# A change to a kernel

A Trainium2 kernel in raw Bass. Each change is traced through the code before it is run; then its result is given, and at the end why.

## The inputs

From the reference program:

~~~python
D_MODEL = 1024
BATCH = 1
SEQ = 512
DEPTH = 2
N_MIXERS = 2
N_ATTN_LAYERS = (DEPTH + 1) // 2
N_POOL_LAYERS = DEPTH // 2
N_HEADS = 8
HEAD_DIM = D_MODEL // N_HEADS // 2
V_DIM = 2 * HEAD_DIM
ATTN_SCALE = HEAD_DIM ** -0.5
Q_BLOCK = 128
POOL_WINDOWS = (2, 4, 8, 16)
N_POOL_GROUPS = len(POOL_WINDOWS)
POOL_GROUP_DIM = D_MODEL // N_POOL_GROUPS
D_FF = 2816
CONV_WIDTH = 3
PLE_DIM = 256
RMS_EPS = 1e-6
kernel_name = "hybrid_diffattn_multipool_convglu_ple"
_drawn_inputs = setup_inputs
def setup_inputs(seed: int = 0) -> dict:
    key = jax.random.key(seed)
    ks = jax.random.split(key, 24)
    f32 = jnp.float32
    def nrm(k, shape, scale):
        return jax.random.normal(k, shape, f32) * scale
    def gain(k, shape):
        return 1.0 + 0.05 * jax.random.normal(k, shape, f32)
    return {
        "x": nrm(ks[0], (BATCH, SEQ, D_MODEL), 1.0),
        "p": nrm(ks[1], (DEPTH, BATCH, SEQ, PLE_DIM), 1.0),
        "mix_norm_g": gain(ks[2], (DEPTH, D_MODEL)),
        "w_qkv": nrm(ks[3], (N_ATTN_LAYERS, D_MODEL, 3 * D_MODEL), D_MODEL ** -0.5),
        "lam_q1": nrm(ks[4], (N_ATTN_LAYERS, HEAD_DIM), 0.1),
        "lam_k1": nrm(ks[5], (N_ATTN_LAYERS, HEAD_DIM), 0.1),
        "lam_q2": nrm(ks[6], (N_ATTN_LAYERS, HEAD_DIM), 0.1),
        "lam_k2": nrm(ks[7], (N_ATTN_LAYERS, HEAD_DIM), 0.1),
        "attn_sub_g": gain(ks[8], (N_ATTN_LAYERS, V_DIM)),
        "w_attn_out": nrm(ks[9], (N_ATTN_LAYERS, N_HEADS * V_DIM, D_MODEL), (N_HEADS * V_DIM) ** -0.5),
        "w_pool": nrm(ks[10], (N_POOL_LAYERS, N_POOL_GROUPS, POOL_GROUP_DIM, POOL_GROUP_DIM), POOL_GROUP_DIM ** -0.5),
        "b_pool": nrm(ks[11], (N_POOL_LAYERS, N_POOL_GROUPS, POOL_GROUP_DIM), 0.02),
        "pool_scale": 0.5 + 0.05 * jax.random.normal(ks[12], (N_POOL_LAYERS, D_MODEL), f32),
        "ffn_norm_g": gain(ks[13], (DEPTH, D_MODEL)),
        "w_up": nrm(ks[14], (DEPTH, D_MODEL, 2 * D_FF), D_MODEL ** -0.5),
        "conv_w": nrm(ks[15], (DEPTH, CONV_WIDTH, 2 * D_FF), CONV_WIDTH ** -0.5),
        "conv_b": nrm(ks[16], (DEPTH, 2 * D_FF), 0.02),
        "w_down": nrm(ks[17], (DEPTH, D_FF, D_MODEL), D_FF ** -0.5),
        "ple_norm_g": gain(ks[18], (DEPTH, D_MODEL)),
        "w_ple_gate": nrm(ks[19], (DEPTH, D_MODEL, D_MODEL), D_MODEL ** -0.5),
        "w_ple_proj": nrm(ks[20], (DEPTH, PLE_DIM, D_MODEL), PLE_DIM ** -0.5),
        "final_norm_g": gain(ks[21], (D_MODEL,)),
    }
def setup_inputs(seed=0):
    import zlib
    import numpy as np
    out = dict(_drawn_inputs(seed))
    spreads = {}
    factors = {'lam_k1': 2.706, 'lam_q2': 2.876, 'b_pool': 8.0, 'conv_b': 3.697, 'ple_norm_g': 6.16}
    for name, (base, spread) in spreads.items():
        noise = np.random.default_rng([zlib.crc32(name.encode()), seed]).standard_normal(out[name].shape)
        drawn = base * np.exp(spread * noise) if base else spread * noise
        out[name] = __import__('jax').numpy.asarray(drawn.astype(out[name].dtype))
    for name, factor in factors.items():
        out[name] = (out[name] * factor).astype(out[name].dtype)
    return out
~~~

## The kernel

This version passes the check below. Parts that the changes do not touch are left out, as marked.

~~~python
import math
from contextlib import ExitStack
import numpy as np
import concourse.bass as bass
from concourse import mybir
F32 = mybir.dt.float32
F32R = mybir.dt.float32r
BF16 = mybir.dt.bfloat16
ALU = mybir.AluOpType
ACT = mybir.ActivationFunctionType
AX_X = mybir.AxisListType.X
P = 128
# ... lines 13 to 29 left out
POOL_KT = D_MODEL // len(POOL_WINDOWS) // P
GROUP = SEQ // P
N_GROUPS = N_HEADS // GROUP
ROW_HEADS = N_HEADS - 1
FFN_PARTS = (8, 8, 6)
SEVEN_PARTS = (0, 1)
SLOTS = 4
WARM_UP = 8
UNIT_BLOCKS = KT
LOOK = 2
PAD = 2
EDGE = max(POOL_WINDOWS)
BAND = P + EDGE
STEPS = ("A11", "S1", "S2", "A12", "S3", "S4", "A22")
RAWS = ("A11", "A12", "A21", "A22")
FREED_BY = {"A11": 4, "A12": 5, "A21": 5, "A22": 7}
QUADS = 2
def plan():
    phases, raws, before, n, r, results = {}, {}, {}, 0, 0, 0
    def add(name, units, blocks, gives, loads=None):
        nonlocal n, r, results
        phases[name], raws[name], before[name] = (n, units, blocks), r, results
        n, r, results = n + units, r + (units if loads is None else loads), results + gives
    add("v", N_GROUPS * KT // 2, KT, 0)
    add("kq", 2 * N_HEADS, KT, 0)
    add("wo", KT, KT, KT)
    add("emb0", 2, KT, 0)
    for layer in range(DEPTH):
# ... lines 58 to 61 left out
        for part, tiles in enumerate(FFN_PARTS):
            add(f"up{layer}{part}", 2 * tiles, KT, 2 * tiles)
            if part in SEVEN_PARTS:
                add(f"down{layer}{part}", QUADS * len(STEPS), KT, QUADS * len(STEPS), QUADS * len(RAWS))
            else:
                add(f"down{layer}{part}", KT, tiles, KT)
        add(f"ple{layer}", KT, KT, 0 if layer else KT)
    return phases, raws, before, n, r
PHASES, RAWS_BEFORE, RESULTS_BEFORE, N_UNITS, N_RAWS = plan()
SEVEN = {f"down{layer}{part}" for layer in range(DEPTH) for part in SEVEN_PARTS}
# ... lines 72 to 80 left out
def raw_slot(r):
    return r % SLOTS
def landed(r, a=0):
    return 16 * (r // SLOTS + 1) + 16 * a
def quad_raw(name, quad, block):
    return RAWS_BEFORE[name] + len(RAWS) * quad + RAWS.index(block)
def raw_freed(r):
    name = next(p for p in reversed(PHASES) if RAWS_BEFORE[p] <= r)
    at = r - RAWS_BEFORE[name]
    if name in SEVEN:
        quad, block = divmod(at, len(RAWS))
        return PHASES[name][0] + len(STEPS) * quad + FREED_BY[RAWS[block]]
# ... lines 93 to 95 left out
def hybrid_trunk(nc, gain_and_x0, xT, pT, weights, final_gain, columns, out, o_rows):
    with ExitStack() as ctx:
# ... lines 98 to 151 left out
        w_raw = [sb(f"w_raw{s}", [P, UNIT_BLOCKS * P], F32) for s in range(SLOTS)]
# ... lines 153 to 159 left out
        w_sum = sb("w_sum", [P, UNIT_BLOCKS * P], F32, product)
# ... lines 161 to 192 left out
        hi_done, lo_done, unit_done, evac_done = sem("hi_done"), sem("lo_done"), sem("unit_done"), sem("evac_done")
# ... lines 194 to 216 left out
        s1_done, s2_done, s3_done, s4_done = sem("s1_done"), sem("s2_done"), sem("s3_done"), sem("s4_done")
# ... lines 218 to 266 left out
        first_sum = small[:, 84:88]
# ... lines 268 to 292 left out
        WO_BANKS = (1, 0, 7, 3)
        WT_BANKS = [(0, 512), (512, 384), (896, 384)]
        def combos_before(name, quad):
            return QUADS * sorted(SEVEN).index(name) + quad
        def nth_seven_tile(layer, part):
            return (layer * len(SEVEN_PARTS) + SEVEN_PARTS.index(part)) * FFN_PARTS[0]
        READS = (("X", 0, 0), ("Z", 1, 1), ("X", 0, 1), ("Y", 0, 0), ("X", 1, 1), ("Z", 0, 1), ("X", 1, 0))
# ... lines 300 to 305 stand in the diff
        @block.sync
        def _(sp):
            def load(r):
                return sp.dma_start(w_raw[raw_slot(r)][:, :], weights[r, :, :])
            for k in range(2):
                half_unit = slice(k * SEQ, (k + 1) * SEQ)
                arrived = raw_in[0] if k else half_in
                sp.dma_start(w_raw[0][:, half_unit], weights[0, :, half_unit]).then_inc(arrived, 16)
# ... lines 314 to 320 left out
            for r in range(SLOTS, N_RAWS):
# ... lines 322 to 324 left out
                sp.wait_ge(lo_done, raw_freed(r - SLOTS))
                load(r).then_inc(raw_in[raw_slot(r)], 16)
# ... lines 327 to 338 left out
        def _(act):
            def split_hi(n, a=0):
                if n >= N_UNITS:
                    return
                if phase_of(n) in SEVEN:
                    return seven_hi(n)
                s, w, r = slot_of(n), blocks_of(n) * P, raw_of(n)
                act.wait_ge(raw_in[raw_slot(r)], landed(r, a))
                if n >= SLOTS:
                    act.wait_ge(unit_done, SLOTS * a + n - SLOTS + 1)
                act.activation(w_hi[s][:, 0:w], w_raw[raw_slot(r)][:, 0:w], ACT.Copy).then_inc(hi_done, 1)
            def seven_hi(n):
                name = phase_of(n)
                quad, at = divmod(n - PHASES[name][0], len(STEPS))
                step, nth = STEPS[at], combos_before(name, quad) + 1
                if step in RAWS:
                    r = quad_raw(name, quad, step)
                    act.wait_ge(raw_in[raw_slot(r)], landed(r))
                    src = w_raw[raw_slot(r)]
                elif step == "S1":
                    act.wait_ge(s1_done, nth)
                    src = w_sum
                elif step == "S2":
                    act.wait_ge(s2_done, nth)
                    src = w_sum
                elif step == "S3":
                    act.wait_ge(s3_done, nth)
                    src = w_raw[raw_slot(quad_raw(name, quad, "A21"))]
                else:
                    act.wait_ge(s4_done, nth)
                    src = w_sum
# ... lines 370 to 391 left out
            act.activation(w_hi[0][:, SEQ:2 * SEQ], w_raw[0][:, SEQ:2 * SEQ], ACT.Copy).then_inc(hi_done, 1)
            x0_high(1)
            x0_square(0)
            for k in range(2, KT):
                x0_high(k)
                if k % 2 == 0:
                    split_hi(k // 2)
# ... lines 399 to 407 left out
            for n in range(4, 7):
                split_hi(n)
# ... lines 410 to 413 left out
            split_hi(7)
# ... lines 415 to 418 left out
            split_hi(8)
            act.wait_ge(lam_sum, 1)
            act.activation(lam_e, bank[1][:, 0:2], ACT.Exp, scale=float(D_MODEL)).then_inc(lam_exp, 1)
            split_hi(9)
# ... lines 423 to 461 left out
            for hd in range(N_HEADS):
                split_hi(FIRST_KQ + 2 * hd + 2)
                k_high(hd)
                if hd == 0:
                    split_hi(FIRST_KQ + 2 * hd + 3)
# ... lines 467 to 469 left out
                if hd:
                    split_hi(FIRST_KQ + 2 * hd + 3)
# ... lines 472 to 479 left out
                if hd == last:
                    split_hi(PHASES["wo"][0] + 2)
                exps(hd)
            split_hi(PHASES["wo"][0] + 3)
            transposed_high(last)
            output_high(last - 1)
            output_square(last, bank[2])
            output_copy(last, bank[2])
            output_rms(last)
# ... lines 489 to 502 stand in the diff
                    split_hi(n, a)
            def residual_tile(name, m, norm, g, dst=x_hi):
                n_sq = KT * norm + m
                act.wait_ge(evac_done, result_of(name, m))
                if g is not None:
                    act.activation(dst[:, m, :], h[:, m, :], ACT.Copy, scale=g).then_inc(xhi_done, 1)
                if n_sq >= 2:
                    act.wait_ge(acc_done, n_sq - 1)
                act.activation(sq[:, n_sq % 2, :], h[:, m, :], ACT.Square).then_inc(sq_done, 1)
            def residual_phase(name, norm, layer, which, look=LOOK, before_last=None):
                for m in range(KT):
                    if m + look < KT + LOOK:
                        split_hi(PHASES[name][0] + m + look)
# ... lines 516 to 527 left out
            def emb_copy(layer, half, n, tiles=range(TT)):
                for m in (half * TT + t for t in tiles):
                    wait_tile(n, m % TT, emb_mm, (2 * layer + half) * (TT - 1))
                    act.activation(emb[:, m, :], bank[4 + m % 3][:, :], ACT.Copy).then_inc(emb_done, 1)
            residual_phase("wo", NORM_FFN0, 0, FFN, look=SLOTS,
                           before_last=lambda: emb_copy(0, 0, PHASES["emb0"][0], range(0, 2)))
            split_hi(PHASES["emb0"][0] + LOOK)
            emb_copy(0, 0, PHASES["emb0"][0], range(2, 4))
            rms_of(NORM_FFN0)
# ... lines 537 to 542 stand in the diff
                    split_hi(PHASES["emb1a"][0] + LOOK)
                    act.wait_ge(icol_done, NORM_MIX1 + 1)
                    def z_high(half, t):
                        wait_tile(PHASES["pool"][0] + half, t, z_mm, half * (TT - 1))
                        act.activation(z_hi[half][:, t, :], z_bank(half * TT + t)[:, :], ACT.Copy,
                                       scale=icol[:, t:t + 1]).then_inc(zhi_done, 1)
                    def pooled_tile(m):
                        residual_tile("pool", m, NORM_FFN1, gain(1, FFN, m))
# ... lines 551 to 556 left out
                    split_hi(PHASES["pool"][0] + LOOK)
                    z_high(1, 0)
                    z_high(1, 1)
                    for m in range(KT):
# ... lines 561 to 563 left out
                        if m in (2, 3):
                            split_hi(PHASES["pool"][0] + m - 1 + LOOK)
                        if 3 <= m < KT - 1:
                            emb_copy(1, 1, PHASES["emb1b"][0], [m - 3])
                    rms_of(NORM_FFN1)
                    split_hi(PHASES["emb1b"][0] + 1 + LOOK)
                    inverse(NORM_FFN1)
                done = 0
# ... lines 572 to 590 stand in the diff
                            if part in SEVEN_PARTS:
                                act.wait_ge(t_done, 2 * a + v + nth_seven_tile(layer, part) + 1)
                                to, src = (slice(B21 * HALF, SHARES * HALF), gt[:, 3 * HALF:]) if v else (
                                    slice(0, B21 * HALF), gt[:, HALF:3 * HALF])
                                act.activation(gs_hi[:, a, to], src, ACT.Copy).then_inc(ghi_done, 1)
# ... lines 596 to 607 stand in the diff
                    norm = (NORM_PLE1 if layer else NORM_PLE0) if part == LAST else None
                    residual_phase(f"down{layer}{part}", norm, layer, PLE)
                    done += tiles
                if layer == DEPTH - 1:
                    break
                name = f"ple{layer}"
                norm = NORM_PLE0
                split_hi(PHASES[name][0] + LOOK)
                rms_of(norm)
                split_hi(PHASES[name][0] + LOOK + 1)
                split_hi(PHASES[name][0] + LOOK + 2)
                inverse(norm)
                for m in range(KT):
                    act.wait_ge(arg_done, KT * layer + m + 1)
                    act.activation(s32[:, :], c32[:, 0, :], ACT.Sigmoid).then_inc(sig_done, 1)
                    if 2 <= m < KT - 1:
                        split_hi(PHASES[name][0] + m + LOOK + 1)
# ... lines 625 to 655 left out
            def first_square(t):
# ... lines 657 to 659 left out
                act.activation(u32[:, 0, 0:SEQ], h_tok[:, t, :], ACT.Square, accum_out=first_sum[:, t:t + 1]).then_inc(first_sq, 1)
# ... lines 661 to 666 left out
            split_hi(TAIL + 2)
            split_hi(TAIL + 3)
            rms_of(NORM_PLE1)
            split_hi(TAIL + 4)
            for m in range(4):
                tokens_copy(m)
            split_hi(TAIL + 5)
            for m in range(4, 8):
                tokens_copy(m)
            split_hi(TAIL + 6)
            table(ACT.Sigmoid)
            act.wait_ge(icol_done, NORM_PLE1 + 1)
            split_hi(TAIL + 7)
# ... lines 680 to 705 left out
        def _(pool):
# ... lines 707 to 744 left out
            for t in range(TT - 1):
                pool.wait_ge(first_sq, t + 1)
                pool.wait_ge(second_sq, t + 1)
                pool.tensor_tensor(token_sum[:, t:t + 1], first_sum[:, t:t + 1], second_sum[:, t:t + 1], ALU.add).then_inc(token_total, 1)
# ... lines 749 to 754 left out
            pool.tensor_tensor(part_sum, first_sum[:, TT - 1:TT], piece_sum, ALU.add).then_inc(last_sq, 1)
        @block.vector
        def _(dve):
            def split_lo(n, a=0):
                if n >= N_UNITS:
                    return
                if phase_of(n) in SEVEN:
                    return seven_lo(n)
                s, w = slot_of(n), blocks_of(n) * P
                dve.wait_ge(hi_done, SLOTS * a + n + 1)
                dve.tensor_tensor(w_lo[s][:, 0:w], w_raw[raw_slot(raw_of(n))][:, 0:w], w_hi[s][:, 0:w].bitcast(F32),
                                  ALU.subtract).then_inc(lo_done, 1)
            def first_sum(name, quad):
                for block in ("A21", "A22"):
                    r = quad_raw(name, quad, block)
                    dve.wait_ge(raw_in[raw_slot(r)], landed(r))
                a21, a22 = (w_raw[raw_slot(quad_raw(name, quad, b))][:, :] for b in ("A21", "A22"))
                n = PHASES[name][0] + len(STEPS) * quad
                if quad:
                    dve.wait_ge(lo_done, n - 1)
                dve.tensor_tensor(w_sum[:, :], a21, a22, ALU.add).then_inc(s1_done, 1)
            def seven_lo(n):
# ... lines 777 to 801 stand in the diff
                b, row, tokens = READS[at]
                first = GROUP * quad + row
                dve.wait_ge(unit_done, n + k + 1)
                if at:
                    dve.wait_ge(evac_done, result_of(name, k - 1))
                dst = h[:, first:first + 3:2, tokens * HALF:(tokens + 1) * HALF]
                dve.tensor_tensor(dst, bank[BANK_OF[quad][b]][:, :].rearrange("p (m c) -> p m c", m=2), dst,
                                  ALU.add).then_inc(evac_done, 1)
            dve.wait_ge(const_done, 3)
            dve.tensor_copy(ones_r[:, :], ones[:, :]).then_inc(ones_done, 1)
            def x_low(norm, m, g, hi=x_hi, lo=x_lo):
                dve.wait_ge(xhi_done, KT * norm + m + 1)
                dve.scalar_tensor_tensor(out=lo[:, m, :], in0=h[:, m, :], scalar=g, in1=hi[:, m, :].bitcast(F32),
                                         op0=ALU.mult, op1=ALU.subtract).then_inc(x_ready, 1)
            def spread(column, parts_sem, before):
# ... lines 817 to 819 left out
                dve.tensor_tensor(lo, column, hi.bitcast(F32), ALU.subtract).then_inc(parts_sem, 1)
# ... lines 821 to 847 left out
            dve.tensor_copy(w_hi[0][:, 0:SEQ], w_raw[0][:, 0:SEQ]).then_inc(half_hi, 1)
            dve.wait_ge(half_hi, 1)
            dve.tensor_tensor(w_lo[0][:, 0:SEQ], w_raw[0][:, 0:SEQ], w_hi[0][:, 0:SEQ].bitcast(F32),
                              ALU.subtract).then_inc(half_lo, 1)
            x0_low(0)
            dve.wait_ge(hi_done, 1)
            dve.tensor_tensor(w_lo[0][:, SEQ:2 * SEQ], w_raw[0][:, SEQ:2 * SEQ], w_hi[0][:, SEQ:2 * SEQ].bitcast(F32),
                              ALU.subtract).then_inc(lo_done, 1)
            x0_low(1)
            sum_squares(NORM_MIX0, 0)
            for k in range(2, KT):
                x0_low(k)
                if k % 2 == 0:
                    split_lo(k // 2)
                sum_squares(NORM_MIX0, k - 1)
            sum_squares(NORM_MIX0, KT - 1)
            def value_low(i):
                dve.wait_ge(vhi_done, i + 1)
                g, t = divmod(i, TT)
                dve.scalar_tensor_tensor(out=v_lo[:, t, g, :], in0=bank[i][:, :], scalar=icol[:, t:t + 1],
                                         in1=v_hi[:, t, g, :].bitcast(F32), op0=ALU.mult, op1=ALU.subtract).then_inc(vlo_done, 1)
# ... lines 869 to 873 left out
            for n in range(4, 7):
                split_lo(n)
# ... lines 876 to 881 left out
            split_lo(7)
            for j in range(DEPTH * PLE_KT):
                dve.wait_ge(pT_hi_done, j + 1)
                dve.tensor_tensor(pT_lo[:, j, :], p_raw[:, j, :], pT_hi[:, j, :].bitcast(F32),
                                  ALU.subtract).then_inc(pT_done, 1)
            split_lo(8)
            dve.wait_ge(lam_exp, 1)
            dve.tensor_tensor(lam, lam_e[:, 0:1], lam_e[:, 1:2], ALU.subtract).then_inc(lam_diff, 1)
            dve.wait_ge(lam_diff, 1)
            dve.tensor_scalar(lam, lam, LAMBDA_INIT, None, ALU.add).then_inc(lam_done, 1)
            split_lo(9)
# ... lines 893 to 899 left out
            def k_low(hd):
                dve.wait_ge(khi_done, hd + 1)
                dve.tensor_tensor(k_lo[:, :], k32, k_hi[:, :].bitcast(F32), ALU.subtract).then_inc(klo_done, 1)
            def q_low(hd):
                dve.wait_ge(qhi_done, hd + 1)
                dve.tensor_tensor(q_lo[:, :], bank[0][:, :], q_hi[:, :].bitcast(F32), ALU.subtract).then_inc(qlo_done, 1)
# ... lines 906 to 921 left out
            def softmax_second(hd):
                for pair in range(2):
                    tiles = slice(2 * pair, 2 * pair + 2)
                    dve.wait_ge(exp_done, 2 * TT * hd + TT * (pair + 1))
                    dve.reciprocal(rsum[:, tiles], sums_of[1][:, tiles]).then_inc(rsum_done, 1)
                    dve.wait_ge(rsum_done, 2 * hd + pair + 1)
                    dve.scalar_tensor_tensor(out=ratio[:, tiles], in0=sums_of[0][:, tiles], scalar=lam, in1=rsum[:, tiles],
                                             op0=ALU.mult, op1=ALU.mult).then_inc(ratio_done, 1)
                    dve.wait_ge(ratio_done, 2 * hd + pair + 1)
                    for qt in (2 * pair, 2 * pair + 1):
                        at, w = key_off(qt), (qt + 1) * P
                        dve.scalar_tensor_tensor(out=probs[:, 0, at:at + w], in0=probs[:, 1, at:at + w],
                                                 scalar=ratio[:, qt:qt + 1], in1=probs[:, 0, at:at + w],
                                                 op0=ALU.mult, op1=ALU.subtract).then_inc(w_done, 1)
                    if pair == 0 and hd:
                        split_lo(PHASES["wo"][0] + 2 if hd == last else FIRST_KQ + 2 * hd + 3)
                dve.scalar_tensor_tensor(out=oeps[hd % 2], in0=sums_of[0], scalar=EPS, in1=sums_of[0],
                                         op0=ALU.mult, op1=ALU.mult).then_inc(oeps_done, 1)
            def transposed_low(hp):
                for b, (at, w) in enumerate(WT_BANKS):
                    dve.wait_ge(wthi_done, 3 * hp + b + 1)
                    dve.tensor_tensor(wT_lo[:, at:at + w], bank[2 + b][:, 0:w], wT_hi[:, at:at + w].bitcast(F32),
                                      ALU.subtract).then_inc(wtlo_done, 1)
# ... lines 945 to 951 left out
            def output_inverse(hp):
                nth = hp - ROW_HEADS
                dve.wait_ge(orms_done, nth + 1)
                dve.reciprocal(oicol, orms_col).then_inc(oicol_done, 1)
                dve.wait_ge(oicol_done, nth + 1)
                hi, lo = col_parts[:, 0:TT], col_parts[:, TT:2 * TT]
                dve.tensor_copy(hi, oicol).then_inc(oparts_done, 1)
                dve.wait_ge(oparts_done, 2 * nth + 1)
                diagonal(0, hi).then_inc(odiag_done, 1)
                dve.tensor_tensor(lo, oicol, hi.bitcast(F32), ALU.subtract).then_inc(oparts_done, 1)
                dve.wait_ge(oparts_done, 2 * nth + 2)
# ... lines 963 to 975 left out
            def output_low(hp):
                dve.wait_ge(ohi_done, hp + 1)
                dve.tensor_tensor(oT_lo[:, hp, :], o32[hp % 2][:, :], oT_hi[:, hp, :].bitcast(F32), ALU.subtract).then_inc(olo_done, 1)
# ... lines 979 to 982 left out
            for hd in range(N_HEADS):
                if hd != 1:
                    split_lo(FIRST_KQ + 2 * hd + 2)
                k_rows(hd)
                k_low(hd)
                if hd == 0:
                    split_lo(FIRST_KQ + 3)
# ... lines 990 to 992 left out
                if hd == 1:
                    split_lo(FIRST_KQ + 2 * hd + 2)
                if hd >= 2:
                    output_norm(hd - 2)
                if hd == last:
                    split_lo(FIRST_KQ + 2 * hd + 3)
# ... lines 999 to 1005 left out
            split_lo(PHASES["wo"][0] + 3)
# ... lines 1007 to 1014 left out
            def residual_phase(name, norm, layer, which, look=LOOK):
                for m in range(KT):
                    n = PHASES[name][0] + m
                    if m + look < KT + LOOK and look < SLOTS:
                        split_lo(n + look)
                    dve.wait_ge(unit_done, n + 1)
                    residual_add(m, bank[WO_BANKS[m % SLOTS] if name == "wo" else m % SLOTS][:, :])
                    if m + look < KT + LOOK and look == SLOTS:
                        split_lo(n + look)
                    if norm is not None and m > 0:
                        x_low(norm, m - 1, gain(layer, which, m - 1))
                        sum_squares(norm, m - 1)
                if norm is not None:
                    x_low(norm, KT - 1, gain(layer, which, KT - 1))
# ... lines 1029 to 1042 stand in the diff
                    split_lo(n, a)
            residual_phase("wo", NORM_FFN0, 0, FFN, look=SLOTS)
# ... lines 1045 to 1050 stand in the diff
                    inverse(NORM_MIX1)
                    def z_low(half, t):
                        i = half * TT + t
                        dve.wait_ge(zhi_done, i + 1)
                        dve.scalar_tensor_tensor(out=z_lo[half][:, t, :], in0=z_bank(i)[:, :],
                                                 scalar=icol[:, t:t + 1], in1=z_hi[half][:, t, :].bitcast(F32),
                                                 op0=ALU.mult, op1=ALU.subtract).then_inc(zlo_done, 1)
                    def add_pooled(m):
# ... lines 1059 to 1065 left out
                    split_lo(PHASES["emb1a"][0] + LOOK)
                    for t in range(TT):
                        z_low(0, t)
                    split_lo(PHASES["pool"][0] + LOOK)
                    z_low(1, 0)
                    for m in range(KT):
# ... lines 1072 to 1074 left out
                        if m == 3:
                            split_lo(PHASES["pool"][0] + 1 + LOOK)
# ... lines 1077 to 1079 left out
                    split_lo(PHASES["pool"][0] + 2 + LOOK)
                    inverse(NORM_FFN1)
                    split_lo(PHASES["emb1b"][0] + 1 + LOOK)
                    dve.wait_ge(inv_done, spread_of[NORM_FFN1])
                dve.memset(u32[:, :, 0:PAD], 0.0).then_inc(pad_zero, 1)
                dve.wait_ge(pad_zero, layer + 1)
                done = 0
# ... lines 1087 to 1093 stand in the diff
                            for c in range(2):
                                n = PHASES[name][0] + 2 * v + c
# ... lines 1096 to 1103 stand in the diff
                                    scalar=tap(layer, 1, j + c * FT), in1=c32[:, c, :],
                                    op0=ALU.mult, op1=ALU.add).then_inc(conv1_done, 1)
                                dve.wait_ge(conv1_done, 2 * pair + c + 1)
                                dve.scalar_tensor_tensor(
                                    out=c32[:, c, :], in0=u32[:, c, PAD - 2:PAD - 2 + SEQ],
                                    scalar=tap(layer, 0, j + c * FT), in1=c32[:, c, :],
                                    op0=ALU.mult, op1=ALU.add).then_inc(conv_done, 1)
                            if part in SEVEN_PARTS:
                                seven_shares(a, v, layer, part, pair)
                                continue
                            dve.wait_ge(silu_done, pair + 1)
                            dve.wait_ge(conv_done, 2 * pair + 2)
                            dve.tensor_tensor(g32[:, :], s32[:, :], c32[:, 1, :], ALU.mult).then_inc(gmul_done, 1)
                            dve.wait_ge(ghi_done, pair + 1)
                            dve.tensor_tensor(g_lo[:, 2 * a + v, :], g32[:, :], g_hi[:, 2 * a + v, :].bitcast(F32),
                                              ALU.subtract).then_inc(glo_done, 1)
                    def seven_shares(a, v, layer, part, pair):
                        down = f"down{layer}{part}"
# ... lines 1122 to 1128 stand in the diff
                            dve.tensor_tensor(gt[:, 0:HALF], s32[:, HALF:], c32[:, 1, HALF:], ALU.mult).then_inc(gmul_half, 1)
                            dve.tensor_tensor(gt[:, HALF:SEQ], s32[:, 0:HALF], c32[:, 1, 0:HALF], ALU.mult).then_inc(gmul_done, 1)
                            dve.wait_ge(gmul_half, nth + 1)
                            dve.wait_ge(gmul_done, pair + 1)
                            dve.tensor_tensor(gt[:, SEQ:3 * HALF], gt[:, 0:HALF], gt[:, HALF:SEQ], ALU.subtract).then_inc(t_done, 1)
                            src, to = gt[:, HALF:3 * HALF], slice(0, B21 * HALF)
                        else:
                            dve.tensor_tensor(gt[:, 3 * HALF:5 * HALF], s32[:, :], c32[:, 1, :], ALU.mult).then_inc(gmul_done, 1)
                            dve.wait_ge(gmul_done, pair + 1)
                            dve.tensor_tensor(gt[:, 5 * HALF:7 * HALF].rearrange("p (x c) -> p x c", x=2),
                                              gt[:, 4 * HALF:5 * HALF].rearrange("p (o c) -> p o c", o=1).broadcast_to((P, 2, HALF)),
                                              gt[:, 0:4 * HALF].rearrange("p (x c) -> p x c", x=2)[:, :, 0:HALF],
                                              ALU.subtract).then_inc(pair_t, 1)
                            dve.wait_ge(pair_t, nth + 1)
                            dve.tensor_tensor(gt[:, 7 * HALF:], gt[:, 3 * HALF:4 * HALF], gt[:, 6 * HALF:7 * HALF],
# ... lines 1144 to 1160 stand in the diff
                    residual_phase(f"down{layer}{part}", norm, layer, PLE)
                    done += tiles
                if layer == DEPTH - 1:
                    break
                name = f"ple{layer}"
                norm = NORM_PLE0
                split_lo(PHASES[name][0] + LOOK)
                inverse(norm)
                if layer == 0:
                    dve.wait_ge(band_set, 2 * G)
                    for mat, width in ((band32, P), (edge32, EDGE)):
                        dve.tensor_tensor(mat[:, :, 0:width], mat[:, :, 0:width],
                                          ident[:, 0:width].rearrange("p (o c) -> p o c", o=1).broadcast_to((P, G, width)),
                                          ALU.subtract).then_inc(band_diff, 1)
                split_lo(PHASES[name][0] + LOOK + 1)
                split_lo(PHASES[name][0] + LOOK + 2)
# ... lines 1177 to 1180 left out
                for m in range(KT):
# ... lines 1182 to 1188 left out
                    if layer == 0 and m == 2:
                        dve.wait_ge(band_done, 3)
                        dve.tensor_tensor(edge_lo[:, :, :], edge32[:, :, :], first_band[:, :, 0:EDGE].bitcast(F32),
                                          ALU.subtract).then_inc(edge_done, 1)
# ... lines 1193 to 1197 left out
                    if 2 <= m < KT - 1:
                        split_lo(n + LOOK + 1)
                sum_squares(NORM_MIX1, KT - 2)
                next_input(KT - 1)
            split_lo(TAIL + 2)
            split_lo(TAIL + 3)
            inverse(NORM_PLE1)
            for n in range(4, 8):
                split_lo(TAIL + n)
# ... lines 1207 to 1258 left out
        def _(pe):
# ... lines 1260 to 1295 left out
            def early_values(k):
# ... lines 1297 to 1302 left out
                pe.wait_ge(lo_done, n + 1)
# ... lines 1304 to 1309 left out
            def values(g, k):
                n = PHASES["v"][0] + (g * KT + k) // 2
                w = slice(k % 2 * SEQ, (k % 2 + 1) * SEQ)
                pe.wait_ge(lo_done, n + 1)
# ... lines 1314 to 1344 left out
            def project(dst, n, tiles):
                done = exact(dst[:, :], [(block_of(slot_of(n), k), (x_hi[:, k, :], x_lo[:, k, :]), no_wait) for k in tiles],
                             start=tiles[0] == 0, stop=tiles[-1] == KT - 1)
                if tiles[-1] == KT - 1:
# ... lines 1349 to 1386 left out
            def output_spread(hp):
                nth = hp - ROW_HEADS
                pe.wait_ge(odiag_done, 2 * nth + 1)
                pe.matmul(bank[6][:, :], ones_r[:, :], diag[:, 0, :], start=True, stop=False)
                pe.wait_ge(odiag_done, 2 * nth + 2)
                pe.matmul(bank[6][:, :], ones_r[:, :], diag[:, 1, :], start=False, stop=True).then_inc(ospread_done, 1)
            def keys(hd, tiles):
                n = FIRST_KQ + 2 * hd
                if tiles[0] == 0:
                    pe.wait_ge(lo_done, n + 1)
# ... lines 1397 to 1402 left out
                project(bank[1], n, tiles)
            def queries(hd, tiles):
                n = FIRST_KQ + 2 * hd + 1
                if tiles[0] == 0:
                    pe.wait_ge(lo_done, n + 1)
# ... lines 1408 to 1413 left out
                project(bank[0], n, tiles)
# ... lines 1415 to 1430 left out
            def wo_part(m, heads, start=False, stop=False):
                n = PHASES["wo"][0] + m
                if start:
                    pe.wait_ge(lo_done, n + 1)
# ... lines 1435 to 1464 left out
            def unit(name, u, a, parts, stop=True):
                pe.wait_ge(lo_done, SLOTS * a + PHASES[name][0] + u + 1)
# ... lines 1467 to 1476 left out
            def embedding(n, layer, m):
                if m % TT == 0:
                    pe.wait_ge(lo_done, n + 1)
# ... lines 1480 to 1490 left out
            def seven_products(name, layer, part, pairs):
# ... lines 1492 to 1494 left out
                def product(quad, at, ks, opens, closes):
                    step = STEPS[at]
                    n = first + len(STEPS) * quad + at
                    w1, w0, at_share = w_hi[slot_of(n)], w_lo[slot_of(n)], slice(SHARE[step] * HALF, (SHARE[step] + 1) * HALF)
                    dst = bank[BANK_OF[quad][INTO[step]]]
                    odd = 0 if step in ("A11", "S1") else 1
                    if opens:
                        pe.wait_ge(lo_done, n + 1)
                        read_before = {"S2": 1, "S3": 3, "S4": 2, "A22": 5}.get(step)
                        if read_before:
                            pe.wait_ge(evac_done, result_of(name, len(READS) * quad + read_before - 1))
                        elif quad:
                            pe.wait_ge(evac_done, result_of(name, {"A11": 0, "S1": 6, "A12": 5}[step]))
                    for m in range(2):
                        for j in ks:
                            if quad == 0 and m == 0:
# ... lines 1511 to 1513 left out
                            begins = step in ("A11", "S1", "A12") and m == 0 and j == 0
# ... lines 1515 to 1528 left out
                for at in range(4, len(STEPS)):
                    product(0, at, pair_range, True, True)
                for at in range(len(STEPS)):
# ... lines 1532 to 1539 left out
            for layer in range(DEPTH):
                if layer:
# ... lines 1542 to 1544 left out
                    def pool_product(half, t):
                        n = PHASES["pool"][0] + half
                        i = half * TT + t
                        if t == 0:
                            pe.wait_ge(lo_done, n + 1)
# ... lines 1550 to 1555 left out
                        for g in range(2):
                            tiles = [half * TT + g * POOL_KT + k for k in range(POOL_KT)]
                            ws = [slice((g * POOL_KT + k) * width, (g * POOL_KT + k + 1) * width) for k in range(POOL_KT)]
                            tok = slice(t * P, (t + 1) * P)
                            pe.wait_ge(x_ready, KT * NORM_MIX1 + tiles[-1] + 1)
                            mm = exact(z_bank(i)[:, g * width:(g + 1) * width], [
                                ((xp_hi[:, c, tok], xp_lo[:, c, tok]), (w_hi[slot_of(n)][:, w], w_lo[slot_of(n)][:, w]),
                                 no_wait) for c, w in zip(tiles, ws)])
# ... lines 1564 to 1597 left out
                for part, tiles in enumerate(FFN_PARTS):
                    name = f"up{layer}{part}"
                    def up_body(a, first):
                        for u in range(SLOTS):
                            parts = x_parts(slot_of(PHASES[name][0] + u), KT * norm + 1 if first and u == 0 else None)
                            if first and u == 1 and layer:
                                weights, moving, ready = parts[KT // 2]
                                def ready_and_spread():
                                    norm_spread(norm)
                                    ready()
                                parts[KT // 2] = (weights, moving, ready_and_spread)
                            unit(name, u, a, parts)
                            if first and u == 0 and layer:
                                norm_sums(norm)
                    if part == 0:
                        up_body(0, True)
                    with pe.Fori(1 if part == 0 else 0, PHASES[name][1] // SLOTS) as a:
                        up_body(a, False)
                    name = f"down{layer}{part}"
                    pairs = layer * FT + sum(FFN_PARTS[:part])
                    if part in SEVEN_PARTS:
# ... lines 1619 to 1623 left out
                    for u in range(2):
                        unit(name, u, 0, down_parts(u, range(tiles - 1), u == 0), stop=False)
                    for u in range(2):
                        exact(bank[u][:, :], down_parts(u, [tiles - 1], True), start=False).then_inc(unit_done, 1)
                    for m in range(2, KT):
                        unit(name, m % SLOTS, m // SLOTS, down_parts(m % SLOTS, range(tiles), False))
# ... lines 1630 to 1653 left out
            for k in range(KT):
                pe.wait_ge(lo_done, TAIL + k // 2 + 1)
# ... lines 1656 to 1671 left out
            for t in range(TT - 1):
                for k in range(KT):
                    if t == 0:
                        pe.wait_ge(lo_done, TAIL + TT + k // 2 + 1)
# ... lines 1676 to 1682 left out
def layout(x, p, mix_norm_g, w_qkv, lam_q1, lam_k1, lam_q2, lam_k2, attn_sub_g, w_attn_out,
# ... lines 1684 to 1691 left out
    def quads(rows):
        tiles = rows.reshape(-1, 2, P, KT, P)
        return [np.concatenate([tiles[j, parity, :, GROUP * quad + 2 * pair + second] for pair in range(2) for j in range(len(tiles))],
                               axis=1)
                for quad in range(QUADS) for second, parity in ((0, 0), (0, 1), (1, 0), (1, 1))]
# ... lines 1697 to 1709 left out
    for layer in range(DEPTH):
# ... lines 1711 to 1716 left out
        for part, tiles in enumerate(FFN_PARTS):
            for j in range(done, done + tiles):
                for c in range(2):
                    units.append(unit(w_up[layer][:, c * D_FF + j * P:c * D_FF + (j + 1) * P], P))
            rows = w_down[layer][done * P:(done + tiles) * P]
            if part in SEVEN_PARTS:
# ... lines 1723 to 1725 left out
            done += tiles
# ... lines 1727 to 1763 left out
~~~

## The check

Each version is built for the chip and then run in the instruction-level simulator with its race detector on. The run must end, and the outputs must be finite and agree with the reference within bounds. A version can fail by a data race, a semaphore race, a deadlock, NaN or inf, wrong values, a read of memory that it has not written, or a refusal by the build. The simulator fills memory that was never written with NaN and refuses most reads of bytes that still belong to an earlier tile.

## Change 1, to the kernel above

~~~diff
--- before.py
+++ after.py
@@ -300,6 +300,8 @@
         SHARE = {"A11": B11, "S1": T1, "S2": T2, "A12": B21, "S3": T3, "S4": B22, "A22": T4}
         INTO = {"A11": "X", "S1": "Z", "S2": "X", "A12": "Y", "S3": "X", "S4": "Z", "A22": "X"}
         BANK_OF = ({"X": 4, "Z": 5, "Y": 6}, {"X": 7, "Z": 4, "Y": 5})
+        def look_of(part):
+            return LOOK + 1 if part in SEVEN_PARTS else LOOK
         half = [slice(0, HEAD_DIM), slice(HEAD_DIM, P)]
         FIRST_KQ = PHASES["kq"][0]
         block = ctx.enter_context(nc.Block())
@@ -489,14 +491,11 @@
             output_high(last)
             def loop(name, body):
                 bodies = PHASES[name][1] // SLOTS
-                alone = 1 if name == "up10" else 0
-                if alone:
-                    body(0, split_ahead=True)
-                with act.Fori(alone, bodies - 1) as a:
+                with act.Fori(0, bodies - 1) as a:
                     body(a)
                 body(bodies - 1)
             def look_hi(name, u, a):
-                n = PHASES[name][0] + u + LOOK
+                n = PHASES[name][0] + u + look_of(int(name[-1]))
                 if isinstance(a, int):
                     split_hi(n + SLOTS * a)
                 else:
@@ -537,6 +536,7 @@
             split_hi(PHASES["emb0"][0] + 1 + LOOK)
             emb_copy(0, 1, PHASES["emb0"][0] + 1)
             inverse(NORM_FFN0)
+            split_hi(PHASES["up00"][0] + 2)
             for layer in range(DEPTH):
                 if layer:
                     rms_of(NORM_MIX1)
@@ -572,19 +572,18 @@
                 for part, tiles in enumerate(FFN_PARTS):
                     name = f"up{layer}{part}"
                     pairs = layer * FT + done
-                    def up_body(a, split_ahead=False):
+                    def up_body(a):
                         for v in range(2):
                             j = 2 * a + v + done
                             pair = 2 * a + v + pairs
                             for c in range(2):
-                                if v + c > 0 or not split_ahead:
-                                    look_hi(name, 2 * v + c, a)
+                                look_hi(name, 2 * v + c, a)
                                 act.wait_ge(evac_done, SLOTS * a + result_of(name, 2 * v + c))
                                 act.activation(c32[:, c, :], u32[:, c, PAD:PAD + SEQ], ACT.Identity,
                                                scale=tap(layer, 2, j + c * FT),
                                                bias=conv_bias(layer, j + c * FT)).then_inc(tap_done, 1)
                                 if part in SEVEN_PARTS and v and c and isinstance(a, int) and a == tiles // 2 - 1:
-                                    split_hi(PHASES[f"down{layer}{part}"][0] + 2)
+                                    split_hi(PHASES[f"down{layer}{part}"][0] + 3)
                                 if c == 0:
                                     act.wait_ge(conv_done, 2 * pair + 1)
                                     act.activation(s32[:, :], c32[:, 0, :], ACT.Silu).then_inc(silu_done, 1)
@@ -596,12 +595,10 @@
                             else:
                                 act.wait_ge(gmul_done, pair + 1)
                                 act.activation(g_hi[:, 2 * a + v, :], g32[:, :], ACT.Copy).then_inc(ghi_done, 1)
-                            if part in SEVEN_PARTS and v and isinstance(a, int) and a == tiles // 2 - 1:
-                                split_hi(PHASES[f"down{layer}{part}"][0] + 3)
                     loop(name, up_body)
                     if part in SEVEN_PARTS:
                         n = PHASES[f"down{layer}{part}"][0]
-                        for k in range(4, QUADS * len(STEPS) + 2):
+                        for k in range(4, QUADS * len(STEPS) + look_of(part + 1)):
                             split_hi(n + k)
                         done += tiles
                         continue
@@ -777,25 +774,28 @@
                 name = phase_of(n)
                 quad, at = divmod(n - PHASES[name][0], len(STEPS))
                 step, nth = STEPS[at], combos_before(name, quad) + 1
-                a11, a12, a21 = (w_raw[raw_slot(quad_raw(name, quad, b))][:, :] for b in ("A11", "A12", "A21"))
-                if step == "S1":
-                    first_sum(name, quad)
+                a11, a21 = (w_raw[raw_slot(quad_raw(name, quad, b))][:, :] for b in ("A11", "A21"))
                 src = {"S1": w_sum[:, :], "S2": w_sum[:, :], "S4": w_sum[:, :], "S3": a21}.get(step)
                 if src is None:
                     src = w_raw[raw_slot(quad_raw(name, quad, step))][:, :]
                 dve.wait_ge(hi_done, n + 1)
                 dve.tensor_tensor(w_lo[slot_of(n)][:, :], src, w_hi[slot_of(n)][:, :].bitcast(F32),
                                   ALU.subtract).then_inc(lo_done, 1)
+                if step == "A11" and quad == 0:
+                    first_sum(name, quad)
                 if step == "S1":
                     dve.wait_ge(lo_done, n + 1)
                     dve.tensor_tensor(w_sum[:, :], w_sum[:, :], a11, ALU.subtract).then_inc(s2_done, 1)
-                if step == "S2":
+                if step == ("S2" if quad else "S1"):
                     dve.wait_ge(s1_done, nth)
                     dve.tensor_tensor(a21, a11, a21, ALU.subtract).then_inc(s3_done, 1)
-                if step == "A12":
-                    dve.wait_ge(s2_done, nth)
-                    dve.wait_ge(lo_done, n)
-                    dve.tensor_tensor(w_sum[:, :], a12, w_sum[:, :], ALU.subtract).then_inc(s4_done, 1)
+                if step == "A12" and quad:
+                    fourth_sum(name, quad)
+            def fourth_sum(name, quad):
+                dve.wait_ge(s2_done, combos_before(name, quad) + 1)
+                dve.wait_ge(lo_done, PHASES[name][0] + len(STEPS) * quad + STEPS.index("S2") + 1)
+                a12 = w_raw[raw_slot(quad_raw(name, quad, "A12"))]
+                dve.tensor_tensor(w_sum[:, :], a12[:, :], w_sum[:, :], ALU.subtract).then_inc(s4_done, 1)
             def seven_read(name, k):
                 n = PHASES[name][0]
                 quad, at = divmod(k, len(READS))
@@ -1029,14 +1029,11 @@
                     sum_squares(norm, KT - 1)
             def loop(name, body):
                 bodies = PHASES[name][1] // SLOTS
-                alone = 1 if name == "up10" else 0
-                if alone:
-                    body(0, split_ahead=True)
-                with dve.Fori(alone, bodies - 1) as a:
+                with dve.Fori(0, bodies - 1) as a:
                     body(a)
                 body(bodies - 1)
             def look_lo(name, u, a):
-                n = PHASES[name][0] + u + LOOK
+                n = PHASES[name][0] + u + look_of(int(name[-1]))
                 if isinstance(a, int):
                     split_lo(n + SLOTS * a)
                 else:
@@ -1045,6 +1042,7 @@
             split_lo(PHASES["emb0"][0] + LOOK)
             inverse(NORM_FFN0)
             split_lo(PHASES["emb0"][0] + 1 + LOOK)
+            split_lo(PHASES["up00"][0] + 2)
             dve.wait_ge(inv_done, spread_of[NORM_FFN0])
             for layer in range(DEPTH):
                 if layer:
@@ -1087,7 +1085,7 @@
                 for part, tiles in enumerate(FFN_PARTS):
                     name = f"up{layer}{part}"
                     pairs = layer * FT + done
-                    def up_body(a, split_ahead=False):
+                    def up_body(a):
                         for v in range(2):
                             j = 2 * a + v + done
                             pair = 2 * a + v + pairs
@@ -1096,8 +1094,7 @@
                                 dve.wait_ge(unit_done, SLOTS * a + n + 1)
                                 dve.tensor_tensor(u32[:, c, PAD:], bank[2 * v + c][:, :], inv[:, :],
                                                   ALU.mult).then_inc(evac_done, 1)
-                                if v + c > 0 or not split_ahead:
-                                    look_lo(name, 2 * v + c, a)
+                                look_lo(name, 2 * v + c, a)
                                 dve.wait_ge(tap_done, 2 * pair + c + 1)
                                 dve.scalar_tensor_tensor(
                                     out=c32[:, c, :], in0=u32[:, c, PAD - 1:PAD - 1 + SEQ],
@@ -1122,7 +1119,7 @@
                         ends = v and isinstance(a, int) and a == tiles // 2 - 1
                         nth = a + nth_seven_tile(layer, part) // 2
                         if ends:
-                            split_lo(PHASES[down][0] + 2)
+                            seven_read(down, 0)
                         dve.wait_ge(silu_done, pair + 1)
                         dve.wait_ge(conv_done, 2 * pair + 2)
                         if v == 0:
@@ -1144,17 +1141,25 @@
                                               ALU.subtract).then_inc(t_done, 1)
                             src, to = gt[:, 3 * HALF:], slice(B21 * HALF, SHARES * HALF)
                         if ends:
-                            seven_read(down, 0)
+                            split_lo(PHASES[down][0] + 3)
                         dve.wait_ge(ghi_done, pair + 1)
                         dve.tensor_tensor(gs_lo[:, a, to], src, gs_hi[:, a, to].bitcast(F32), ALU.subtract).then_inc(glo_done, 1)
                     loop(name, up_body)
                     if part in SEVEN_PARTS:
                         down = f"down{layer}{part}"
-                        n, last_read = PHASES[down][0], QUADS * len(STEPS) - 1
-                        for k in range(3, QUADS * len(STEPS) + 2):
+                        n, steps = PHASES[down][0], QUADS * len(STEPS)
+                        seven_read(down, 1)
+                        split_lo(n + 4)
+                        seven_read(down, 2)
+                        fourth_sum(down, 0)
+                        seven_read(down, 3)
+                        split_lo(n + 5)
+                        for k in range(6, steps + look_of(part + 1)):
                             split_lo(n + k)
-                            if 1 <= k - 2 <= last_read:
+                            if k - 2 < steps:
                                 seven_read(down, k - 2)
+                            if k == len(STEPS):
+                                first_sum(down, 1)
                         done += tiles
                         continue
                     norm = (NORM_PLE1 if layer else NORM_PLE0) if part == LAST else None
~~~

### Trace

1. The hunks, in order.
 - `look_of(part)`: 3 for parts 0 and 1, 2 for part 2.
 - Scalar `loop`: `split_ahead` removed; `look_hi` uses `look_of`.
 - Scalar after emb0: extra `split_hi(up00 + 2)`.
 - Scalar `up_body`: `split_hi(down + 2)` becomes `down + 3`; the later `down + 3` split goes; the tail is `range(4, 14 + look_of(part + 1))`.
 - Vector `seven_lo`: `first_sum(name, 0)` moves to A11; s3 for quad 0 moves to S1; s4 becomes `fourth_sum`.
 - Vector `loop`, `look_lo`, emb0: the same lookahead edits.
 - Vector `seven_shares`: `seven_read(down, 0)` comes earlier, `split_lo(down + 3)` replaces `down + 2`.
 - Vector tail: reads 1, 2, 3 interleaved with splits 4, 5; `first_sum(down, 1)` at k = 7.
 Buffers: w_raw, w_hi, w_lo, w_sum, banks 4 to 7, h; semaphores hi_done, lo_done, s1 to s4, evac_done, unit_done.

2. Are all units split exactly once and in order? For up00 (16 units), emb0 + 1 + LOOK = emb0 + 3 = up00 + 1, since emb0 has 2 units. The new line adds up00 + 2. The loop with look 3 gives up00 + 3 to up00 + 18, so down00 + 2 is the last. In the last body a = 3, u = 3: n = up00 + 15 + 3 = down00 + 2. Then `split_hi(down + 3)`, then 4 to 16. Down has 14 units, so 14, 15, 16 are up01 + 0, 1, 2. Part 1 repeats, with tail `range(4, 14 + look_of(2))` = 4 to 15, ending at up02 + 1. up02 with look 2 starts at up02 + 2. This is contiguous on the Scalar side.

3. Layer 1: what stands before up10? Formerly the alone body skipped unit (0, u = 0), that is up10 + 2, because `split_hi(emb1b + 1 + LOOK)` had been issued. Does emb1b + 3 equal up10 + 2? If emb1b has one unit, up10 = emb1b + 1 and emb1b + 3 = up10 + 2. The old skip of look at u = 0, up10 + 0 + 2, agrees. The new loop starts at up10 + 3, so it follows directly. Closed on both engines, which both print that split.

4. Fori with symbolic a: bodies 0 to 2 in the loop, last body unrolled. For a = 2, u = 3: up + 11 + 3 = up + 14, inside the phase. u = 1, 2, 3 of a symbolic body have base offset `PHASES + u + 3`, at most up + 6, and `else` passes `split_hi(n, a)`. There `phase_of(n)` is up for all bases. `raw_of(n)` with `landed(r, a)` = 16(r // 4 + 1) + 16a holds, because slots advance by 4 per a. Up00 raw indices are consecutive. Closed.

5. Vector order in the last up body of part 0, a = 3. v = 0: look_lo(0) gives up + 15; look_lo(1) gives down + 0 (A11), which now also runs first_sum(quad 0). v = 1: look_lo(2) gives down + 1 (S1); look_lo(3) gives down + 2 (S2). Then `seven_shares` for v = 1.
 first_sum at A11: `wait_ge(raw_in, landed(r))` for A21, A22, which are raws 2, 3 of the phase. A load of raw r waits for `lo_done >= raw_freed(r - 4)`, that is, the splits of the four up units before: up + 12 to up + 15. A22's slot predecessor is up + 15, already split. No cycle.
 Is w_sum free? It is allocated in `product`, whose definition is left out. The previous user was the old version's first_sum at S1, after look_lo(2). The new one runs one half-body earlier, in the up phase before v = 0's seven_shares; up phases use u32, c32, s32, gt. The previous S4 reader in an earlier phase is long done for part 1: up01's own A11 comes after a whole up phase. Which buffer shares w_sum's bytes is not printed.

6. s3 in quad 0 at S1: `a21 <- a11 - a21`, waiting s1_done >= nth. A11's readers ahead of the s2 and s3 subtractions are activation n (hi_done waited) and the split on Vector. A21's reader is first_sum, whose completion is s1_done. In S1, `w_sum <- w_sum - a11` waits lo_done n + 1, and its Scalar reader waited hi_done n + 1. Scalar's S3 waits s3_done and A21 landed. Closed. What about the slot's release: FREED_BY A11 = 4 means lo_done >= base + 4, after the S3... index 3 is A12. A12's split comes in order after S1's sums on Vector; does that completion imply that the s2 and s3 subtractions are complete? They are issued before A12's subtraction on the same in-order Vector queue, in the former order s3 in S2 was also before A12. The count 4 is A12's lo_done. Formerly S2's s3 stood directly before A12's split, so the new spacing is larger. A21, freed at 5: S3's split, which waits hi_done and follows. A12 freed at 5: lo_done 5 is S3's split!

7. So A12's raw buffer, read by s4, may be overwritten once lo_done reaches base + 5. Formerly s4 was issued in seven_lo of A12 (index 3), before the S3 split (index 4). Now for quad 0, where does fourth_sum stand? In the tail: `seven_read(down, 1)`, `split_lo(n + 4)`, `seven_read(down, 2)`, `fourth_sum(down, 0)`. split_lo(n + 4) is the S3 split; its increment takes lo_done to n + 5 before fourth_sum is even issued.
 The diff does not touch `FREED_BY = {"A11": 4, "A12": 5, ...}`, and raw_freed returns `PHASES[name][0] + 7 * quad + 5` for A12.
 The load: `sp.wait_ge(lo_done, raw_freed(r - SLOTS))`, then a DMA into `w_raw[raw_slot(r)]`. For quad 0's A12 (phase raw 1), the load is phase raw 5, quad 1's A12, in the same slot. SP loads in order: raw 4 waits base + 4, raw 5 waits base + 5. Both are satisfied at S3's lo_done.

8. Does anything else hold that load until fourth_sum has read? Between them Vector does `seven_read(down, 2)`: `unit_done >= n + 3` and evac_done, so it waits for the S2 product on TensorE, which itself waits lo_done. SP waits nothing but lo_done in the printed lines; lines 322 to 324 stand inside that loop and are not printed, but the load statement's printed guard is lo_done. A DMA of 128 x 4 KiB (512 KiB) starts soon after, about 2 µs fixed by the Trainium skill's DMA page. fourth_sum waits s2_done and lo_done base + 3, nothing from the DMA. So the write of quad 1's A12 and fourth_sum's read of quad 0's A12 are unordered.

9. Could it be that lo_done for S3 is withheld? split_lo(n + 4) waits hi_done n + 5, and its subtraction increments lo_done on completion. fourth_sum comes after it on Vector, behind a read that waits for the TensorE product. Nothing withholds it. For quad 1, s4 stays in A12, before S3's split, so that case is unaffected.

10. Remaining places. Quad 1's `first_sum(down, 1)` at k = 7 waits lo_done >= n + 6 after the quad-0 S4 split, so w_sum is free. Scalar has split A11 of quad 1 and waits s1_done at S1, produced on Vector. TensorE's S4 wait for read 1 and S3's for read 2 are met by reads 0 to 3 ahead of split 5. S4 hi waits s4_done, after fourth_sum. seven_read(down, 3) needs unit_done n + 4, the A12 product, whose lo is done. Reads 4 onward: k = 6 gives read 4, needing the S3 product. No cycle is visible.

11. Weighing. The splits are contiguous, and no deadlock shows. The new lateness of `fourth_sum(down, 0)` relative to S3's lo_done leaves the A12 slot unprotected: SP may refill it while the Vector engine still has to read it. Formerly the issue order carried it. The race detector should meet it in the first down phase, down00, before any comparison of values. The forecast is a data race on w_raw.

Verdict before the run: it fails with a data race (chance of passing: 8 in 100).

### Result

The version failed with a data race.

~~~text
RaceCondition: Single-core race (core 0)
READ(w_raw3) without proper synchronization with prior op WRITE(w_raw3) that updates raw_in3 to 224, but this READ only waited on raw_in3 >= 208. The prior op is SDMA packets on HWDGE queue of SP (qSPDynamicHW) engines 0,1,2,3,4,5,6,7,8,9,10,11,12,13,14,15 (#65 on engine 0).
Prior Instruction I-169 :  SP DMACopy wait:S[lo_done]>=55 out=[dt.float32@w_raw3_set:[[1024, 128], [1, 1024]]] in=[dt.float32@in_weights_set+7208960:[[1024, 128], [1, 1024]]] queue=qSPDynamicHW mode=Copy oob_is_err=True cce_op=AluOpType.bypass single_packet=False ant_dge_precooked=True  update:S[raw_in3]+=16
Current Instruction I-3450 : DVE TensorTensor wait:S[lo_done]>=53 out=[dt.float32@w_sum_set:[[1024, 128], [1, 1024]]] in=[dt.float32@w_raw3_set:[[1024, 128], [1, 1024]], dt.float32@w_sum_set:[[1024, 128], [1, 1024]]] op=AluOpType.subtract  update:S[s4_done]++1
~~~

## Trying a fix

Step 7 found it. Raw 51, A12 of down00's quad 0, waited for raw_in3 >= 208; I-169 loads raw 55 (224) at lo_done >= 50 + 5. I-3450 is the late `fourth_sum`. Releasing A12 at 6, S4's split, orders the load behind `s4_done`.

~~~diff
--- before.py
+++ after.py
@@ -43,5 +43,5 @@
 STEPS = ("A11", "S1", "S2", "A12", "S3", "S4", "A22")
 RAWS = ("A11", "A12", "A21", "A22")
-FREED_BY = {"A11": 4, "A12": 5, "A21": 5, "A22": 7}
+FREED_BY = {"A11": 4, "A12": 6, "A21": 5, "A22": 7}
 QUADS = 2
 def plan():
~~~

S4's split waits for its `hi_done`, which Scalar gives only after `s4_done`, so lo_done >= 56 follows the read. Later loads wait behind this one on SP, but quad 0's four blocks were loaded earlier and quad 1's A11 is first split at k = 7, so no cycle appears. Quad 1's A12 is released later too, before up01 + 1 needs it. The left-out definition of `product` and later phases remain the risk. Chance of passing: 85 in 100.

The patched version passed the check.

The pass confirms that the A12 release was the fault; the patched version was not run on a chip. The patch cures it and leaves every moved line of the change in place. It orders more than is needed in two places: quad 1's A12, whose s4 still runs in its A12 step, is held one count longer than it needs, and in both quads the load that refills A21's slot, free at 5, stands on SP behind one that now waits for 6. The load after it waits for 7 in any case. No other printed release count needs mending.

## Why change 1 failed

The code's semaphores give the rule: a slot's release count must be reachable only after the slot's last reader. Before the change quad 0's s4 stood in `seven_lo`'s A12 step, ahead of the S3 split on the same Vector queue, so the old count covered it. On a chip the load could overwrite A12 before the subtraction reads it and leave a wrong `w_sum`.

The trace in hindsight. Steps 7 and 8 decided it, and the message and the pass bear them out.

Step 6 has a false aside: "Formerly S2's s3 stood directly before A12's split". For quad 0 the old code ran s3 inside `split_lo(PHASES[down][0] + 2)`, then the `gt` products, the share subtractions and `seven_read(down, 0)`, and only then the A12 split in the tail. The same step says that Scalar's S3 waits for "A21 landed". The printed S3 branch of `seven_hi` waits for `s3_done` alone; the landing is ordered through the `raw_in` wait in `first_sum`, whose `s1_done` s3 waits for. The verdict depends on neither.

Step 3 assumed one unit in emb1b and step 5 left `product` open, both on left-out lines; step 8 rested on lines not printed inside the load loop. The patched version keeps the early `first_sum` and passes, which settles the `w_sum` doubt and the deadlock doubts for the simulator.

To carry over. When a change moves a buffer's reader later on an engine's queue, compare its new place with the semaphore count that releases the buffer for refill, and check that this count can only be reached after the moved read.
